# A change to a kernel

A Trainium2 kernel in raw Bass. Each change is traced through the code before it is run; then its result is given, and at the end why.

## The inputs

From the reference program:

~~~python
D_MODEL = 1024
BATCH = 1
SEQ = 256
DEPTH = 2
GRID_W = 64
CTX_LEN = 256
N_EVEN = (DEPTH + 1) // 2
N_ODD = DEPTH // 2
N_MOD = 6
NORM_EPS = 1e-6
ROPE_BASE = 10000.0
Q_BLOCK = 128
NEG_INF = -1e30
A_GROUPS = 4
A_GROUP_DIM = 128
A_WIDTH = A_GROUPS * A_GROUP_DIM
CHUNK = 128
B_HEADS = 4
B_HEAD_DIM = 64
B_WIDTH = B_HEADS * 2 * B_HEAD_DIM
EVEN_IN = 2 * A_WIDTH + 3 * B_WIDTH
C_HEADS = 8
C_HEAD_DIM = 64
C_WIDTH = C_HEADS * C_HEAD_DIM
WIN_H = 8
WIN_W = 16
D_HEADS = 4
D_NOPE = 64
D_ROPE = 32
D_VDIM = 128
Q_LORA = 256
KV_LORA = 128
D_WIDTH = D_HEADS * D_VDIM
ODD_IN = 3 * C_WIDTH + Q_LORA + KV_LORA + D_ROPE
MIX_WIDTH = A_WIDTH + B_WIDTH
D_FF = 2816
N_EXPERTS = 8
TOP_K = 2
D_FF_EXPERT = 3584
kernel_name = 'hybrid_diffusion_trunk'
~~~

The reference program's inputs, by name, type and shape:

~~~text
x: float32 [1, 256, 1024]
c: float32 [1, 1024]
ctx: float32 [1, 256, 1024]
c_ctx: float32 [1024]
w_mod: float32 [2, 1024, 6144]
b_mod: float32 [2, 6144]
norm_g: float32 [2, 4, 1024]
ev_w_in: float32 [1, 1024, 2560]
ev_w_out: float32 [1, 1024, 1024]
sgu_w: float32 [1, 4, 128, 128]
sgu_b: float32 [1, 4, 128]
sgu_g: float32 [1, 512]
diff_lq1: float32 [1, 64]
diff_lk1: float32 [1, 64]
diff_lq2: float32 [1, 64]
diff_lk2: float32 [1, 64]
diff_subln_g: float32 [1, 128]
ffn_w1: float32 [1, 1024, 2816]
ffn_w3: float32 [1, 1024, 2816]
ffn_w2: float32 [1, 2816, 1024]
od_w_in: float32 [1, 1024, 1952]
od_w_out: float32 [1, 1024, 1024]
na_rpb: float32 [1, 8, 15, 31]
mla_gq: float32 [1, 256]
mla_w_uq: float32 [1, 256, 384]
mla_gkv: float32 [1, 128]
mla_w_ukv: float32 [1, 128, 768]
router_w: float32 [1, 1024, 8]
moe_w1: float32 [1, 8, 1024, 3584]
moe_w3: float32 [1, 8, 1024, 3584]
moe_w2: float32 [1, 8, 3584, 1024]
~~~

## The kernel

This version passes the check below. Parts that the changes do not touch are left out, as marked.

~~~python
import math
import numpy as np
import concourse.bass as bass
from concourse import mybir
from contextlib import ExitStack
F32 = mybir.dt.float32
F32R = mybir.dt.float32r
I32 = mybir.dt.int32
U32 = mybir.dt.uint32
ALU = mybir.AluOpType
ACT = mybir.ActivationFunctionType
AX = mybir.AxisListType.X
P = 128
D = 1024
KT = D // P
CTX = 256
TOK = 512
# ... lines 18 to 27 left out
OD_IN = 1952
FF = 2816
FT = FF // P
NE = 8
FFE = 3584
JE = FFE // 512
UNIT = 2048
NRAW = 6
NSPLIT = 2
NSP_E = 3
# ... lines 38 to 44 stand in the diff
    i = np.arange(P)
# ... lines 46 to 56 left out
    start = np.clip(q - WIN_W // 2, 0, GRID - WIN_W)
# ... lines 58 to 63 stand in the diff
        inv = (1.0 / (np.float32(10000.0) ** (np.arange(n, dtype=np.float32) / np.float32(n)))).astype(np.float32)
# ... lines 65 to 72 left out
    return c, tab.reshape(P, 4 * SEQ)
# ... lines 74 to 106 stand in the diff
    for j in range(1, JE):
        order += [("a", j), ("b", j), ("d", j - 1)]
    return order + [("d", JE - 1)]
ORDER = expert_order()
NU = 2 * len(ORDER)
def trunk(nc, w, out):
    ctx = ExitStack()
    with ctx:
        def sb(name, shape, dt=F32):
            return ctx.enter_context(nc.sbuf_tensor(name, shape, dt))
        sems = {}
        def S(name):
            if name not in sems:
                sems[name] = ctx.enter_context(nc.semaphore(name))
            return sems[name]
        RAW = sb("raw_weights", [P, NRAW, UNIT])
        SPH = sb("split_high", [P, NSPLIT, UNIT], F32R)
        SPL = sb("split_low", [P, NSPLIT, UNIT], F32R)
        X = sb("residual", [P, KT, TOK])
        HH = sb("h_high", [P, KT, TOK], F32R)
        HL = sb("h_low", [P, KT, TOK], F32R)
        Y = sb("y", [P, KT, TOK])
        CON = sb("constants", [P, C_ALL])
        TAB = sb("angles", [P, 4, SEQ])
        IDR = sb("ident_r", [P, P], F32R)
# ... lines 132 to 137 stand in the diff
        OVS = ExitStack()
# ... lines 139 to 145 left out
        PS = [ctx.enter_context(nc.psum_tensor(f"bank{i}", [P, 512], F32)) for i in range(8)]
        ident, ones = CON[:, C_ID:C_ID + P], CON[:, C_ONE:C_ONE + P]
# ... lines 148 to 157 left out
        PB = Y[:, 0:4, :]
# ... lines 159 to 163 left out
        G = ov(0, FT * 512, FT, 512)
# ... lines 165 to 171 left out
        UNITS = weight_units(w)
# ... lines 173 to 182 stand in the diff
            elif kind == "latent":
                latent_at = r
                release.append(("mla_full", 12))
            else:
# ... lines 187 to 194 stand in the diff
            g = u % NSP_E
            if g < NSPLIT:
                return SPH[:, g, :], SPL[:, g, :]
# ... lines 198 to 202 left out
        def norm(name, nt, src, width, dim, ready, scratch=(SQ, RS)):
# ... lines 204 to 208 left out
        N = {
            "n0": norm("n0", KT, xs(0), TOK, D, ("x_in", lambda t: t + 1)),
            "n1": norm("n1", KT, ys(0), TOK, D, ("y_evac0", lambda t: t + 1)),
            "n2": norm("n2", KT, xs(0), TOK, D, ("n1_res", lambda t: t + 1)),
            "n3": norm("n3", KT, ys(0), TOK, D, ("ffn_evac", lambda t: KT)),
            "n4": norm("n4", KT, xs(0), TOK, D, ("n3_res", lambda t: t + 1)),
# ... lines 215 to 226 left out
        for i, name in enumerate(NORMS):
            N[name]["tiles_before"], N[name]["index"] = tiles, i
# ... lines 229 to 250 stand in the diff
            ins.then_inc(S("vector_step"), 1)
            dve.wait_ge(S("vector_step"), own_steps[0])
        def dve_rstd(dve, n):
            dve.wait_ge(*norm_root(n["name"]))
# ... lines 255 to 258 left out
        def dve_modulate(dve, n, c0, full=False):
            nt, wd = n["nt"], n["width"]
# ... lines 261 to 263 left out
                dve.tensor_tensor(TMP[:, t % 2, :wd], n["src"](t), RS[:, :wd], ALU.mult)\
# ... lines 265 to 274 left out
        def act_modulate(act, n, l, which, c0, full=False):
            a, sh = mod_vectors(l, which)
            nt, wd = n["nt"], n["width"]
# ... lines 278 to 289 left out
        def dve_residual(dve, n, l, which, c0):
            gg = VEC[:, l, 2 * which + 1]
            nt, wd = n["nt"], n["width"]
            def tmp(t):
                dve.tensor_tensor(TMP[:, t % 2, :wd], n["src"](t), RS[:, :wd], ALU.mult)\
# ... lines 295 to 307 left out
        def act_split(act, s):
            r = split_at[s]
            act.wait_ge(S(f"raw{r % NRAW}"), need[r])
            if s >= NSPLIT:
                act.wait_ge(*unit_used(s - NSPLIT))
            act.activation(SPH[:, s % NSPLIT, :], raw_of(r), ACT.Copy).then_inc(S("split_high_done"), 1)
        def dve_split(dve, s):
# ... lines 315 to 330 stand in the diff
            for j in range(2):
                if free[j] is not None:
                    pe.wait_ge(*free[j])
                parts = 1 if kind == "f" else 2
                for q in range(parts):
                    for k in range(KT):
                        if hready is not None and j == 0 and q == 0:
                            pe.wait_ge(S(hready), k + 1)
                        if kind == "f":
                            a = slice(256 * k + offs[j], 256 * k + offs[j] + P)
                            m = three(pe, banks[j][:, :TOK - c0], hi[:, a], lo[:, a], HH[:, k, c0:TOK],
                                      HL[:, k, c0:TOK], k == 0, k == KT - 1)
                        else:
                            tt = 2 * j + q
                            a, b = slice(P * tt, P * tt + P), slice(256 * k, 256 * k + 256)
                            m = three(pe, banks[j][:, 256 * q:256 * q + 256], HH[:, k, a], HL[:, k, a],
                                      hi[:, b], lo[:, b], k == 0, k == KT - 1)
# ... lines 348 to 371 stand in the diff
            return dve.scalar_tensor_tensor(VEC[:, l, which], MOD[:, l, m:m + 8, :], plus_one, g, ALU.add, ALU.mult)
        att0 = []
# ... lines 374 to 396 left out
        def pe_attention(pe, a, units, between=None):
            for i in range(len(units) + 2):
                if i < len(units):
                    u = units[i]
                    if i >= 2:
                        pe.wait_ge(S(f"exp{a}"), i - 1)
                    for m in range(len(u["q"])):
                        last = pe.matmul(PS[2 * (i % 2) + m][:, :P * u["nk"]], u["q"][m], u["k"][m],
                                         start=True, stop=True)
                    last.then_inc(S(f"scores{a}"), 1)
                if between is not None:
                    between(i)
                if 1 <= i <= len(units):
                    u = units[i - 1]
                    pe.wait_ge(S(f"prob{a}"), i)
                    if i >= 2:
                        pe.wait_ge(S(f"pt{a}"), i - 1)
                    for kt in range(u["nk"]):
                        last = pe.transpose(PS[4][:, P * kt:P * kt + P], PB[:, 2 * ((i - 1) % 2), P * kt:P * kt + P],
                                            ident)
                    last.then_inc(S(f"ptrans{a}"), 1)
                if i >= 2:
                    u = units[i - 2]
                    pe.wait_ge(S(f"pt{a}"), i - 1)
                    if i >= 3:
                        pe.wait_ge(S(f"o_evac{a}"), i - 2)
                    for kt in range(u["nk"]):
                        last = pe.matmul(PS[5][u["o"], :P], u["v"][kt], PT[:, i % 2, P * kt:P * kt + P],
                                         start=(kt == 0), stop=(kt == u["nk"] - 1))
                    last.then_inc(S(f"o{a}"), 1)
        def act_attention(act, a, units):
            for i in range(len(units) + 2):
                if i < len(units):
# ... lines 430 to 434 left out
                    for m in range(len(u["q"])):
                        src = PB[:, 2 * (i % 2), :n] if u["bias"] else PS[2 * (i % 2) + m][:, :n]
# ... lines 437 to 519 left out
        def dve_rope(dve, l):
            for i, (x, r, c, s) in enumerate(ropes(l)):
# ... lines 522 to 529 left out
                dve.tensor_tensor(x, t1, t2, ALU.add).then_inc(S(f"roped{l}"), 1)
        block = ctx.enter_context(nc.Block())
        @block.sync
        def _(sp):
            sp.dma_start(CON[:, :], w["consts"]).then_inc(S("consts_in"), 16)
# ... lines 535 to 544 left out
            sp.dma_start(OV[V_SUB:V_SUB + 1, P:2 * P], w["diff_subln_g"]).then_inc(S("rows_in"), 16)
# ... lines 546 to 552 stand in the diff
                        dst = dst.rearrange("p (k n) -> p k n", k=shape[0])
                    sp.dma_start(dst, src).then_inc(S(f"raw{r % NRAW}"), 16)
            def expert_load(b, e, u):
                kind, j = ORDER[u // 2]
                i = u % 2
                if kind == "d":
                    src = w["moe_w2"][0][e].rearrange("(k p) n -> p k n", p=P)[:, 4 * j + 2 * i:4 * j + 2 * i + 2, :]
                    dst = RAW[:, u % NRAW, :].rearrange("p (k n) -> p k n", k=2)
                else:
                    m = w["moe_w1" if kind == "a" else "moe_w3"][0][e].rearrange("(k p) n -> p k n", p=P)
                    src = m[:, 4 * i:4 * i + 4, 512 * j:512 * j + 512]
                    dst = RAW[:, u % NRAW, :].rearrange("p (k n) -> p k n", k=4)
                sp.dma_start(dst, src).then_inc(S(f"eraw{u % NRAW}"), 16)
            def experts(b):
                g0 = b * NE * NU
                for u in range(NRAW):
                    if b == 0:
                        sem, v = release[len(UNITS) - NRAW + (u - len(UNITS)) % NRAW]
# ... lines 571 to 583 left out
            for r in range(len(UNITS)):
                if r >= NRAW:
                    sem, v = release[r - NRAW]
# ... lines 587 to 598 left out
        def _(pool):
            pool.dma_start(Y[:, 0:4, :].rearrange("p (t f) n -> p t (f n)", t=2),
                           w["ctx"][0].rearrange("(t p) d -> p t d", p=P)).then_inc(S("tokens_in"), 16)
            pool.dma_start(Y[:, 4:8, :].rearrange("p (t f) n -> p t (f n)", t=2),
                           w["x"][0].rearrange("(t p) d -> p t d", p=P)).then_inc(S("tokens_in"), 16)
            for i, k in enumerate(("diff_lq1", "diff_lk1", "diff_lq2", "diff_lk2")):
# ... lines 605 to 612 stand in the diff
                if i >= 2:
# ... lines 614 to 626 left out
                pool.tensor_tensor(b, b, neg, ALU.add).then_inc(S("bias_ready"), 1)
        @block.scalar
        def _(act):
            act.wait_ge(S("consts_in"), 16)
            act.activation(IDR[:, :], ident, ACT.Copy).then_inc(S("ident_r"), 1)
# ... lines 632 to 650 stand in the diff
                    elif s < 4:
# ... lines 652 to 654 left out
                    elif s < 8:
                        act.activation(QK[:, 2 * (s - 4) + j, :], b[:, :], ACT.Copy).then_inc(S("ev_evac"), 1)
# ... lines 657 to 664 left out
            for g in range(4):
# ... lines 666 to 672 stand in the diff
                    act.wait_ge(S("squares_used"), N[f"sub{h - 2}"]["tiles_before"] + 1)
                act_squares(act, n)
                act_root(act, n)
# ... lines 676 to 715 stand in the diff
            act_squares(act, N["n3"])
            act_root(act, N["n3"])
# ... lines 718 to 728 stand in the diff
                    elif s < 4:
                        act.activation(KC[:, 2 * (s - 2) + j, :], b[:, :], ACT.Copy).then_inc(S("od_evac"), 1)
# ... lines 731 to 734 left out
                    elif s == 6:
                        act.activation(CQ[:, j, :], b[:, :SEQ], ACT.Copy).then_inc(S("od_evac"), 1)
                    elif j == 0:
                        act.activation(CKV, b[:, :], ACT.Copy).then_inc(S("od_evac"), 1)
# ... lines 739 to 745 left out
            for i in range(12):
                act.wait_ge(S("mla_full"), i + 1)
                b = PS[i % 2]
                if i < 4:
                    act.activation(QD[0:96, i, :], b[0:96, :SEQ], ACT.Copy).then_inc(S("mla_evac"), 1)
                elif i < 8:
# ... lines 752 to 765 stand in the diff
            act_squares(act, N["n6"])
            act_root(act, N["n6"])
            act_modulate(act, N["n6"], 1, 1, 256, full=True)
            for i in range(4):
                act.wait_ge(S("htok_full"), i + 1)
                t, f = i // 2, i % 2
                act.activation(HTH[:, t, 512 * f:512 * f + 512], PS[i][:, :], ACT.Copy).then_inc(S("htok_high"), 1)
            act.wait_ge(S("top_diff"), 1)
            act.activation(RT[:, 64:66], RT[:, 66:68], ACT.Exp).then_inc(S("top_exp"), 1)
            def experts(b):
                g0 = b * NE * NU
                for i in range(4):
                    act.wait_ge(S("pt_full"), 4 * b + i + 1)
                    act.activation(MPT[:, 2 * i:2 * i + 2, :], PS[i][:, :].rearrange("p (e n) -> p e n", e=2),
                                   ACT.Copy).then_inc(S("mpt_done"), 1)
# ... lines 781 to 789 left out
                with act.Fori(0, NE) as e:
                    for i, (kind, j) in enumerate(ORDER):
# ... lines 792 to 798 left out
                        kind, j = ORDER[i - 1]
# ... lines 800 to 810 left out
                    for c in range(2):
                        act.wait_ge(S("yg"), e * 2 + (2 * NE * b + c + 1))
                        act.activation(YEH[:, 512 * c:512 * c + 512],
                                       YG[:, 2 * c:2 * c + 2, :].rearrange("p a n -> p a n") if False else
                                       YG[:, 2 * c:2 * c + 2, :], ACT.Copy).then_inc(S("ye_high"), 1)
# ... lines 816 to 821 left out
            for i in range(4):
                act.wait_ge(S("out_full"), i + 1)
                act.activation(OUTT[:, i // 2, 512 * (i % 2):512 * (i % 2) + 512], PS[i][:, :], ACT.Copy)\
# ... lines 825 to 830 stand in the diff
            dve.tensor_copy(BM[:, :], PS[0][:, 0:96]).then_inc(S("cols_done"), 1)
# ... lines 832 to 845 left out
            for f in range(KT):
                dve.wait_ge(S("x_full"), f + 1)
# ... lines 848 to 862 stand in the diff
                        last = dve.bn_stats(Y[:, 5, 8 * t:8 * t + 6], SV[:, t, :])
# ... lines 864 to 869 left out
                if s == 5:
                    dve.wait_ge(S("sgu_std"), 1)
                    link(dve, dve.reciprocal(SM[:, 40:44], SM[:, 36:40]))
                    for t in range(TT):
# ... lines 874 to 888 stand in the diff
                if g >= 2:
                    dve.wait_ge(S("sgu_out"), g - 1)
                bias = SBB[:, P * g:P * g + P].rearrange("p (o n) -> p o n", o=1).to_broadcast([P, TT, P])
# ... lines 892 to 897 left out
                dve.wait_ge(S("sgu_high"), g + 1)
# ... lines 899 to 905 stand in the diff
                dve.scalar_tensor_tensor(OUN[:, h, :], OUN[:, h, :], SM[:, 24:25], n["rs"], ALU.mult, ALU.mult)\
                   .then_inc(S("sub_out"), 1)
            for h in range(4):
# ... lines 909 to 948 stand in the diff
            dve_rstd(dve, N["n3"])
            dve.wait_ge(S("ffn_evac"), 8)
            dve_residual(dve, N["n3"], 0, 1, 0)
# ... lines 952 to 959 stand in the diff
                for t in range(tiles):
# ... lines 961 to 970 stand in the diff
# ... lines 971 to 982 left out
            dve.wait_ge(S("direct_used"), len(direct_at))
# ... lines 984 to 1023 left out
            def experts(b):
# ... lines 1025 to 1048 left out
                with dve.Fori(0, NE) as e:
                    for i, (kind, j) in enumerate(ORDER):
# ... lines 1051 to 1057 left out
                        kind, j = ORDER[i - 1]
# ... lines 1059 to 1096 left out
        def _(pe):
            pe.wait_ge(S("consts_in"), 16)
            pe.wait_ge(S("rows_in"), 8 * 16)
            pe.transpose(PS[0][:, 0:96], OV[0:96, 0:P], CON[0:96, C_ID:C_ID + 96]).then_inc(S("cols_full"), 1)
# ... lines 1101 to 1104 left out
            for f in range(KT):
                if f >= 2:
                    pe.wait_ge(S("x_in"), f - 1)
                for t in range(TT):
                    c = f * P
                    src = Y[:, 2 * t:2 * t + 2, :].rearrange("p f n -> p (f n)")[:, c:c + P]
                    last = pe.transpose(PS[f % 2][:, P * t:P * t + P], src, ident)
                last.then_inc(S("x_full"), 1)
            pe.wait_ge(S("raw0"), need[0])
# ... lines 1114 to 1131 stand in the diff
            pe.wait_ge(S("ev_evac"), 20)
            for g in range(4):
# ... lines 1134 to 1137 left out
                                     start=True, stop=True)
# ... lines 1139 to 1170 stand in the diff
                    k = 2 * d + r
                    pe.wait_ge(S("gk_low"), k + 1)
                    for m in range(8):
                        a = slice(D * r + P * m, D * r + P * m + P)
                        last = three(pe, PS[m][:, :], hi[:, a], lo[:, a], HH[:, k % 4, :], HL[:, k % 4, :],
                                     k == 0, k == FT - 1)
                    last.then_inc(S("gk_used"), 1)
            pe.wait_ge(S("ffn_evac"), 8)
# ... lines 1179 to 1192 stand in the diff
            for i in range(12):
                if i == 0:
                    pe.wait_ge(S("latent"), 1)
                if i == 4:
                    pe.wait_ge(S("latent"), 2)
# ... lines 1198 to 1213 left out
# ... lines 1214 to 1224 stand in the diff
            r = direct_at[-1]
            pe.wait_ge(S(f"raw{r % NRAW}"), need[r])
            rw = raw_of(r)[:, 0:64].rearrange("p (k n) -> p k n", k=KT)
            pe.wait_ge(S("n6_h"), KT)
# ... lines 1229 to 1232 left out
            last.then_inc(S("direct_used"), 1)
# ... lines 1234 to 1250 left out
            def experts(b):
# ... lines 1252 to 1283 left out
                def up(e, i, xkind, j):
# ... lines 1285 to 1297 left out
                def turn(e, j):
# ... lines 1299 to 1302 left out
                    for k in range(4):
                        src = g[:, k // 2, P * (k % 2):P * (k % 2) + P]
                        last = pe.transpose(PS[6][:, P * k:P * k + P], src, ident)
                    last.then_inc(S("gt_full"), 1)
                def down(e, i, j):
# ... lines 1308 to 1361 left out
            for i in range(4):
                pe.wait_ge(S("n7_res"), 4 * (i % 2) + 4)
                for k in range(4):
                    src = X[:, 4 * (i % 2) + k, CTX + P * (i // 2):CTX + P * (i // 2) + P]
# ... lines 1366 to 1386 left out
~~~

## The check

Each version is built for the chip and then run in the instruction-level simulator with its race detector on. The run must end, and the outputs must be finite and agree with the reference within bounds. A version can fail by a data race, a semaphore race, a deadlock, NaN or inf, wrong values, a read of memory that it has not written, or a refusal by the build. The simulator fills memory that was never written with NaN and refuses most reads of bytes that still belong to an earlier tile. The race detector takes semaphore waits and drains, with what follows from them, as order. Queue order serves between TensorE's matmuls and transposes, except in the row-tile case below; on another engine it does not order a compute instruction's write after an earlier compute instruction's read, whatever the distance. It also counts as data races, when nothing orders them, two engines on one PSUM bank and 32-partition quadrant, reads included; two matmuls from different row tiles of one tiling mode into one bank and quadrant; and two Pool instructions in which different Q7 cores both read or both write the same 16 partitions, the cores being counted from each operand's start partition. A wait on an engine's compute instruction covers its earlier compute instructions. Most reads of SBUF or PSUM bytes last written under another tensor's name are refused, padding included.

## Change 1, to the kernel above

~~~diff
--- before.py
+++ after.py
@@ -38,7 +38,8 @@
 CAP = 128
 LAM_INIT = 0.8 - 0.6 * math.exp(-0.3 * 0)
 C_ID, C_ONE, C_R0, C_R1, C_TRI, C_IOTA, C_MASK, C_NEG = 0, 128, 256, 384, 480, 608, 736, 800
-C_ALL = 864
+C_SEL = 864
+C_ALL = 896
 V_NG, V_C, V_GQ, V_GKV, V_SUB, V_SG, V_ALL = 0, 64, 80, 82, 83, 84, 88
 def constants():
     c = np.zeros((P, C_ALL), np.float32)
@@ -58,6 +59,8 @@
     inside = (k[None, :] >= start[:, None]) & (k[None, :] < start[:, None] + WIN_W)
     c[:, C_MASK:C_MASK + GRID] = inside
     c[:, C_NEG:C_NEG + GRID] = np.where(inside, 0.0, -1e30)
+    for r in range(64):
+        c[r, C_SEL + 2 * (r % 16) + (r // 16) % 2] = 1.0
     t = np.arange(SEQ)
     def angles(dim):
         n = dim // 4
@@ -74,33 +77,28 @@
 def weight_units(w):
     def cols(m, c0, n=256):
         return [(0, (KT, n), m.rearrange("(k p) n -> p k n", p=P)[:, :, c0:c0 + n])]
-    def mod(l, m):
-        return "direct", cols(w["w_mod"][l], 256 * m)
-    units = [("direct", [(0, (4, P), w["sgu_w"][0].rearrange("g p q -> p g q"))])]
-    units += [mod(0, m) for m in range(8)]
+    def mods(l, m0, m1):
+        return [("split", f"mod{l}", cols(w["w_mod"][l], 256 * m)) for m in range(m0, m1)]
+    units = [("direct", "sgu", [(0, (4, P), w["sgu_w"][0].rearrange("g p q -> p g q"))])]
+    units += mods(0, 0, 8)
     for s in range(10):
-        units.append(("split", cols(w["ev_w_in"][0], 256 * s)))
-        if s < 8:
-            units += [mod(0, 8 + 2 * s), mod(0, 9 + 2 * s)]
-    units += [mod(1, m) for m in range(24)]
-    units += [("split", cols(w["ev_w_out"][0], 256 * s)) for s in range(4)]
+        units.append(("split", "ev", cols(w["ev_w_in"][0], 256 * s)))
+        units += mods(0, 8 + 2 * s, min(10 + 2 * s, 24))
+    units += [("split", "evo", cols(w["ev_w_out"][0], 256 * s)) for s in range(4)]
     for s in range(FT // 2):
-        units += [("split", cols(w["ffn_w1"][0], 256 * s)), ("split", cols(w["ffn_w3"][0], 256 * s))]
+        units += [("split", "up", cols(w["ffn_w1"][0], 256 * s)), ("split", "up", cols(w["ffn_w3"][0], 256 * s))]
+        units += mods(1, s, min(s + 1, 8))
     down = w["ffn_w2"][0].rearrange("(k p) n -> p k n", p=P)
-    units += [("split", [(0, (2, D), down[:, 2 * s:2 * s + 2, :])]) for s in range(FT // 2)]
+    units += [("split", "down", [(0, (2, D), down[:, 2 * s:2 * s + 2, :])]) for s in range(FT // 2)]
     od = w["od_w_in"][0]
-    units += [("split", cols(od, 256 * s)) for s in range(7)]
-    units.append(("split", cols(od, OD_IN - 256)))
-    units.append(("latent", [(0, (2, 384), w["mla_w_uq"][0].rearrange("(k p) n -> p k n", p=P)),
-                             (768, (768,), w["mla_w_ukv"][0])]))
-    units += [("split", cols(w["od_w_out"][0], 256 * s)) for s in range(4)]
-    units.append(("direct", [(0, (KT, NE), w["router_w"][0].rearrange("(k p) n -> p k n", p=P))]))
+    for s in range(8):
+        units.append(("split", "od", cols(od, min(256 * s, OD_IN - 256))))
+        units += mods(1, 8 + 2 * s, 10 + 2 * s)
+    units.append(("latent", "latent", [(0, (2, 384), w["mla_w_uq"][0].rearrange("(k p) n -> p k n", p=P)),
+                                       (768, (768,), w["mla_w_ukv"][0])]))
+    units += [("split", "odo", cols(w["od_w_out"][0], 256 * s)) for s in range(4)]
+    units.append(("direct", "router", [(0, (KT, NE), w["router_w"][0].rearrange("(k p) n -> p k n", p=P))]))
     return units
-S_EV, S_EVO = 0, 10
-S_UP, S_DOWN = S_EVO + 4, S_EVO + 4 + FT
-S_OD = S_DOWN + FT // 2
-S_ODO = S_OD + 8
-S_END = S_ODO + 4
 NORMS = ["n0", "sub0", "sub1", "sub2", "sub3", "n1", "n2", "n3", "n4", "cq", "ckv", "n5", "n6", "n7"]
 def expert_order():
     order = [("a", 0), ("b", 0)]
@@ -132,6 +130,9 @@
         BM = sb("b_mod_cols", [P, 96])
         VC = sb("vector_cols", [P, V_ALL])
         SC = sb("silu_c", [P, KT, 2])
+        SCR = sb("silu_c_halves", [P, 4 * KT + P], F32R)
+        MROW = sb("mod_row_buffers", [36, 512])
+        MT = sb("mod_tiles", [64, 2, P])
         MOD = sb("modulation", [P, 2, 48, 2])
         VEC = sb("affine", [P, 2, 4, KT, 2])
         SM = sb("small", [P, 64])
@@ -173,10 +174,15 @@
         need, count = [], [0] * NRAW
         release, ns, nd = [], 0, 0
         split_at, direct_at = [], []
-        for r, (kind, parts) in enumerate(UNITS):
+        of = {}
+        full_after = []
+        for r, (kind, stage, parts) in enumerate(UNITS):
             count[r % NRAW] += 16 * len(parts)
             need.append(count[r % NRAW])
             if kind == "split":
+                of.setdefault(stage, []).append(ns)
+                full_after.append((full_after[-1] if ns else 0)
+                                  + (0 if stage == "down" else 1 if stage[:3] == "mod" else 2))
                 ns += 1
                 split_at.append(r)
                 release.append(("split_low_done", ns))
@@ -187,8 +193,16 @@
                 nd += 1
                 direct_at.append(r)
                 release.append(("direct_used", nd))
-        assert ns == S_END
-        raw_base = list(count)
+        stage_of = [UNITS[r][1] for r in split_at]
+        def run(stage):
+            s, last, out_, i = of[stage][0], of[stage][-1], [], 0
+            while s <= last or (s < ns and stage_of[s][:3] == "mod"):
+                mod = stage_of[s][:3] == "mod"
+                out_.append((s, None if mod else i))
+                i += not mod
+                s += 1
+            return out_
+        mod_index = {s: i for i, s in enumerate(of["mod0"] + of["mod1"])}
         def raw_of(r):
             return RAW[:, r % NRAW, :]
         def esplit(u):
@@ -229,22 +243,25 @@
             tiles += N[name]["nt"]
         def norm_root(name):
             return S("norm_root"), N[name]["index"] + 1
+        def act_square(act, n, t):
+            act.wait_ge(S(n["ready"][0]), n["ready"][1](t))
+            if t >= 2:
+                act.wait_ge(S("squares_used"), n["tiles_before"] + t - 1)
+            act.activation(n["sq"][:, t % 2, :n["width"]], n["src"](t), ACT.Square).then_inc(S("squares"), 1)
         def act_squares(act, n):
             for t in range(n["nt"]):
-                act.wait_ge(S(n["ready"][0]), n["ready"][1](t))
-                if t >= 2:
-                    act.wait_ge(S("squares_used"), n["tiles_before"] + t - 1)
-                act.activation(n["sq"][:, t % 2, :n["width"]], n["src"](t), ACT.Square)\
-                   .then_inc(S("squares"), 1)
+                act_square(act, n, t)
         def act_root(act, n):
             act.wait_ge(S("squares_used"), n["tiles_before"] + n["nt"])
             act.activation(n["rs"][:, :n["width"]], PS[6][:, :n["width"]], ACT.Sqrt,
                            bias=SM[:, 0:1], scale=1.0 / n["dim"]).then_inc(S("norm_root"), 1)
+        def pe_sum(pe, n, t):
+            pe.wait_ge(S("squares"), n["tiles_before"] + t + 1)
+            pe.matmul(PS[6][:, :n["width"]], ones, n["sq"][:, t % 2, :n["width"]],
+                      start=(t == 0), stop=(t == n["nt"] - 1)).then_inc(S("squares_used"), 1)
         def pe_sums(pe, n):
             for t in range(n["nt"]):
-                pe.wait_ge(S("squares"), n["tiles_before"] + t + 1)
-                pe.matmul(PS[6][:, :n["width"]], ones, n["sq"][:, t % 2, :n["width"]],
-                          start=(t == 0), stop=(t == n["nt"] - 1)).then_inc(S("squares_used"), 1)
+                pe_sum(pe, n, t)
         own_steps = [0]
         def link(dve, ins):
             own_steps[0] += 1
@@ -315,16 +332,23 @@
             dve.wait_ge(S("split_high_done"), s + 1)
             dve.tensor_tensor(SPL[:, s % NSPLIT, :], raw_of(split_at[s]), SPH[:, s % NSPLIT, :].bitcast(F32),
                               ALU.subtract).then_inc(S("split_low_done"), 1)
+        def upto(eng, one):
+            at = [0]
+            def to(s):
+                while at[0] <= min(s, ns - 1):
+                    one(eng, at[0])
+                    at[0] += 1
+            return to
         def three(pe, ps, wh, wl, xh, xl, first, last):
             pe.matmul(ps, wh, xh, start=first, stop=False)
             pe.matmul(ps, wh, xl, start=False, stop=False)
             return pe.matmul(ps, wl, xh, start=False, stop=last)
         def bank_full(s, j):
-            return S("bank_full"), 2 * (s if s < S_DOWN else s - FT // 2) + j + 1
+            return S("bank_full"), full_after[s] - 1 + j
         def unit_used(s):
-            if S_DOWN <= s < S_OD:
-                return S("gk_used"), 2 * (s - S_DOWN) + 2
-            return bank_full(s, 1)
+            if s in of["down"]:
+                return S("gk_used"), 2 * of["down"].index(s) + 2
+            return S("bank_full"), full_after[s]
         def gemm_unit(pe, s, kind, c0, banks, free, hready=None, offs=(0, 128)):
             hi, lo = SPH[:, s % NSPLIT, :], SPL[:, s % NSPLIT, :]
             pe.wait_ge(S("split_low_done"), s + 1)
@@ -348,24 +372,44 @@
                 if j == 0:
                     m.then_inc(S("bank_full"), 1)
             m.then_inc(S("bank_full"), 1)
-        def mod_unit(pe, d, l, m):
-            r = direct_at[d]
-            pe.wait_ge(S(f"raw{r % NRAW}"), need[r])
-            for j in range(2):
-                c = 96 * l + 4 * m + 2 * j
-                for k in range(KT):
-                    a = 256 * k + 128 * j
-                    last = pe.matmul(PS[7][:, c:c + 2], raw_of(r)[:, a:a + P], SC[:, k, :],
-                                     start=(k == 0), stop=(k == KT - 1))
-            last.then_inc(S("direct_used"), 1)
-        def dve_mod(dve, step, l, m0, m1):
-            n = m1 - m0
-            dve.tensor_tensor(MOD[:, l, m0:m1, :],
-                              PS[7][:, 96 * l + 2 * m0:96 * l + 2 * m1].rearrange("p (m v) -> p m v", v=2),
-                              BM[:, 48 * l + m0:48 * l + m1].rearrange("p (m o) -> p m o", o=1)
-                              .to_broadcast([P, n, 2]),
-                              ALU.add).then_inc(S("mod_evac"), 1)
-            dve.wait_ge(S("mod_evac"), step)
+        def pe_mod(pe, s):
+            i = mod_index[s]
+            if i % 2 == 0 and i >= 2:
+                pe.wait_ge(S("mod_rows"), i // 2)
+            pe.wait_ge(S("split_low_done"), s + 1)
+            o = PS[7][:, 256 * (i % 2):256 * (i % 2) + 256]
+            for k in range(KT):
+                for half in (SPH, SPL):
+                    last = pe.matmul(o, SCR[:, 4 * k:4 * k + P], half[:, s % NSPLIT, 256 * k:256 * k + 256],
+                                     start=(k == 0 and half is SPH), stop=(k == KT - 1 and half is SPL))
+            last.then_inc(S("bank_full"), 1)
+        def act_mod(act, s):
+            i = mod_index[s]
+            if i % 2 == 0:
+                return
+            n = i // 2
+            act.wait_ge(*unit_used(s))
+            if n >= 2:
+                act.wait_ge(S("mod_moved"), 64 * (n - 1))
+            act.activation(MROW[32 * (n % 2):32 * (n % 2) + 4, :], PS[7][0:4, :], ACT.Copy).then_inc(S("mod_rows"), 1)
+        def pool_mod(pool, n):
+            pool.wait_ge(S("mod_rows"), n + 1)
+            if n >= 8 and n % 4 == 0:
+                pool.wait_ge(S("mod_full"), n // 4 - 1)
+            for r in range(4):
+                pool.dma_start(MT[16 * r + 4 * (n % 4):16 * r + 4 * (n % 4) + 4, (n // 4) % 2, :],
+                               MROW[32 * (n % 2) + r:32 * (n % 2) + r + 1, :].rearrange("r (m c) -> r m c", m=4)).then_inc(S("mod_moved"), 16)
+        def pe_mod_third(pe, t):
+            pe.wait_ge(S("mod_moved"), 64 * 4 * (t + 1))
+            pe.matmul(PS[6][:, 0:32], MT[0:64, t % 2, :], CON[0:64, C_SEL:C_SEL + 32],
+                      start=True, stop=True).then_inc(S("mod_full"), 1)
+        def dve_mod_third(dve, t):
+            l, m0 = t // 3, 16 * (t % 3)
+            dve.wait_ge(S("mod_full"), t + 1)
+            dve.tensor_tensor(MOD[:, l, m0:m0 + 16, :], PS[6][:, 0:32].rearrange("p (m v) -> p m v", v=2),
+                              BM[:, 48 * l + m0:48 * l + m0 + 16].rearrange("p (m o) -> p m o", o=1)
+                              .to_broadcast([P, 16, 2]), ALU.add).then_inc(S("mod_evac"), 1)
+            dve.wait_ge(S("mod_evac"), t + 1)
         def dve_affine(dve, l, which, plus_one, m):
             g = VC[:, V_NG + 8 * (4 * l + which):V_NG + 8 * (4 * l + which) + 8]\
                 .rearrange("p (m o) -> p m o", o=1).to_broadcast([P, KT, 2])
@@ -546,7 +590,7 @@
             sp.dma_start(OV[V_SG:V_SG + 4, P:2 * P], w["sgu_g"][0].rearrange("(m p) -> m p", p=P))\
               .then_inc(S("rows_in"), 16)
             def load(r):
-                for off, shape, src in UNITS[r][1]:
+                for off, shape, src in UNITS[r][2]:
                     n = int(np.prod(shape))
                     dst = raw_of(r)[:, off:off + n]
                     if len(shape) == 2:
@@ -605,8 +649,12 @@
                 pool.dma_start(OV[:, 256 + 64 * i:320 + 64 * i], bass.AP(w[k].tensor, 0, [[0, P], [1, 64]]))\
                     .then_inc(S("lambda_in"), 16)
             pool.dma_start(TAB[:, :, :].rearrange("p a b -> p (a b)"), w["angles"]).then_inc(S("angles_in"), 16)
+            for n in range(4):
+                pool_mod(pool, n)
             pool.wait_ge(S("x_in"), KT)
             pool.dma_start(SBB, bass.AP(w["sgu_b"].tensor, 0, [[0, P], [1, 512]])).then_inc(S("sgu_b_in"), 16)
+            for n in range(4, 24):
+                pool_mod(pool, n)
             pool.wait_ge(S("n4_hl"), KT)
             for i in range(NB_):
                 h, qb = att1[i]["bias"]
@@ -632,19 +680,29 @@
             act.wait_ge(S("cols_done"), 2)
             act.activation(SC[:, :, 0], VC[:, V_C:V_C + 8], ACT.Silu)
             act.activation(SC[:, :, 1], VC[:, V_C + 8:V_C + 16], ACT.Silu).then_inc(S("silu_c"), 1)
+            act.wait_ge(S("silu_c"), 1)
+            act.wait_ge(S("halves_clear"), 1)
+            act.activation(SCR[:, 0:4 * KT].rearrange("p (k c) -> p k c", c=4)[:, :, 0:2], SC[:, :, :], ACT.Copy)\
+               .then_inc(S("silu_high"), 1)
+            to = upto(act, act_split)
+            to(0)
             act.wait_ge(S("lam_dots"), 1)
             act.activation(SM[:, 4:6], SM[:, 2:4], ACT.Exp).then_inc(S("lam_exp"), 1)
-            act_split(act, S_EV)
             act.wait_ge(S("eps"), 1)
-            act_squares(act, N["n0"])
+            for s in range(8):
+                to(s + 1)
+                act_mod(act, s)
+                act_square(act, N["n0"], s)
             act_root(act, N["n0"])
             act.wait_ge(S("affine"), 1)
             act_modulate(act, N["n0"], 0, 0, 0)
-            for s in range(10):
-                if s + 1 < 10:
-                    act_split(act, S_EV + s + 1)
+            for g, s in run("ev"):
+                to(g + 1)
+                if s is None:
+                    act_mod(act, g)
+                    continue
                 for j in range(2):
-                    act.wait_ge(*bank_full(S_EV + s, j))
+                    act.wait_ge(*bank_full(g, j))
                     b = PS[j]
                     if s < 2:
                         act.activation(U[:, 2 * s + j, :], b[:, :], ACT.Gelu_apprx_tanh).then_inc(S("ev_evac"), 1)
@@ -666,7 +724,6 @@
                 act.wait_ge(S("sgu_out"), g + 1)
                 act.activation(HH[:, g, :], U[:, g, :], ACT.Copy).then_inc(S("sgu_high"), 1)
             act_attention(act, 0, att0)
-            act_split(act, S_EVO)
             for h in range(4):
                 n = N[f"sub{h}"]
                 if h >= 2:
@@ -676,40 +733,38 @@
             for h in range(4):
                 act.wait_ge(S("sub_out"), h + 1)
                 act.activation(HH[:, 4 + h, :], OUN[:, h, :], ACT.Copy).then_inc(S("sub_high"), 1)
-            for s in range(4):
-                if s + 1 < 4:
-                    act_split(act, S_EVO + s + 1)
+            for g, s in run("evo"):
+                to(g + 1)
                 for j in range(2):
-                    act.wait_ge(*bank_full(S_EVO + s, j))
+                    act.wait_ge(*bank_full(g, j))
                     act.activation(Y[:, 2 * s + j, :], PS[j][:, :], ACT.Copy).then_inc(S("y_evac0"), 1)
-            act_split(act, S_UP)
             act_squares(act, N["n1"])
             act_root(act, N["n1"])
             act_squares(act, N["n2"])
             act_root(act, N["n2"])
             act_modulate(act, N["n2"], 0, 1, 0)
-            for s in range(FT):
-                if s + 1 < FT:
-                    act_split(act, S_UP + s + 1)
+            for g, s in run("up"):
+                to(g + 1)
+                if s is None:
+                    act_mod(act, g)
+                    continue
                 if s % 2 == 0:
                     p = s // 2
                     for j in range(2):
-                        act.wait_ge(*bank_full(S_UP + s, j))
+                        act.wait_ge(*bank_full(g, j))
                         if p >= 2:
                             act.wait_ge(S("g_done"), 2 * (p - 2) + j + 1)
-                        act.activation(Y[:, 2 * (p % 2) + j, :], PS[4 * (p % 2) + j][:, :], ACT.Silu)\
+                        act.activation(Y[:, 2 * (p % 2) + j, :], PS[(4 * p + j) % 6][:, :], ACT.Silu)\
                            .then_inc(S("silu_done"), 1)
-            act_split(act, S_DOWN)
             for k in range(FT):
                 act.wait_ge(S("g_done"), k + 1)
                 if k == 0:
-                    act.wait_ge(*unit_used(S_DOWN - 1))
+                    act.wait_ge(*unit_used(of["up"][-1]))
                 if k >= 4:
                     act.wait_ge(S("gk_used"), k - 3)
                 act.activation(HH[:, k % 4, :], G[:, k, :], ACT.Copy).then_inc(S("gk_high"), 1)
-                if k % 2 == 1 and k // 2 + 1 < FT // 2:
-                    act_split(act, S_DOWN + k // 2 + 1)
-            act_split(act, S_OD)
+                if k % 2 == 1:
+                    to(of["down"][k // 2] + 1)
             act.wait_ge(S("gk_used"), FT)
             for m in range(4):
                 act.activation(Y[:, m, :], PS[m][:, :], ACT.Copy).then_inc(S("ffn_evac"), 1)
@@ -718,11 +773,13 @@
             act_squares(act, N["n4"])
             act_root(act, N["n4"])
             act_modulate(act, N["n4"], 1, 0, 0)
-            for s in range(8):
-                if s + 1 < 8:
-                    act_split(act, S_OD + s + 1)
+            for g, s in run("od"):
+                to(g + 1)
+                if s is None:
+                    act_mod(act, g)
+                    continue
                 for j in range(2):
-                    act.wait_ge(*bank_full(S_OD + s, j))
+                    act.wait_ge(*bank_full(g, j))
                     b = PS[j]
                     if s < 2:
                         act.activation(QC[:, 2 * s + j, :], b[:, :SEQ], ACT.Copy).then_inc(S("od_evac"), 1)
@@ -752,14 +809,12 @@
                     act.activation(KD[0:64, i - 4, :], b[0:64, :], ACT.Copy).then_inc(S("mla_evac"), 1)
                 else:
                     act.activation(VD[:, i - 8, :], b[:, :], ACT.Copy).then_inc(S("mla_evac"), 1)
-            act.wait_ge(*unit_used(S_ODO - 1))
+            act.wait_ge(*unit_used(of["odo"][0] - 1))
             act_attention(act, 1, att1)
-            act_split(act, S_ODO)
-            for s in range(4):
-                if s + 1 < 4:
-                    act_split(act, S_ODO + s + 1)
+            for g, s in run("odo"):
+                to(g + 1)
                 for j in range(2):
-                    act.wait_ge(*bank_full(S_ODO + s, j))
+                    act.wait_ge(*bank_full(g, j))
                     act.activation(Y[:, 2 * s + j, 256:512], PS[j][:, :SEQ], ACT.Copy).then_inc(S("y_evac1"), 1)
             act_squares(act, N["n5"])
             act_root(act, N["n5"])
@@ -825,6 +880,7 @@
                    .then_inc(S("out_ready"), 1)
         @block.vector
         def _(dve):
+            dve.memset(SCR[:, :].bitcast(F32), 0.0).then_inc(S("halves_clear"), 1)
             link(dve, dve.memset(SM[:, :], 0.0))
             dve.memset(SM[:, 0:1], EPS).then_inc(S("eps"), 1)
             dve.wait_ge(S("cols_full"), 2)
@@ -848,15 +904,20 @@
                 dve.tensor_copy(X[:, f, :], PS[f % 2][:, :]).then_inc(S("x_in"), 1)
             dve.wait_ge(S("direct_used"), 1)
             dve.tensor_copy(WST, PS[2][:, :]).then_inc(S("wst"), 1)
-            dve_split(dve, S_EV)
-            dve.wait_ge(S("direct_used"), 9)
-            dve_mod(dve, 1, 0, 0, 16)
+            dve.wait_ge(S("silu_high"), 1)
+            scr = SCR[:, 0:4 * KT].rearrange("p (k c) -> p k c", c=4)
+            dve.tensor_tensor(scr[:, :, 2:4], SC[:, :, :], scr[:, :, 0:2].bitcast(F32), ALU.subtract)\
+               .then_inc(S("silu_low"), 1)
+            to = upto(dve, dve_split)
+            to(8)
+            dve_mod_third(dve, 0)
             dve_affine(dve, 0, 0, 1.0, 8).then_inc(S("affine"), 1)
             dve_rstd(dve, N["n0"])
             dve_modulate(dve, N["n0"], 0)
-            for s in range(10):
-                if s + 1 < 10:
-                    dve_split(dve, S_EV + s + 1)
+            for g, s in run("ev"):
+                to(g + 1)
+                if s == 6:
+                    dve_mod_third(dve, 1)
                 if s == 4:
                     dve.wait_ge(S("ev_evac"), 8)
                     for t in range(TT):
@@ -874,15 +935,14 @@
                         last = dve.tensor_scalar(SV[:, t, :], SV[:, t, :], Y[:, 5, 64 + 2 * t:65 + 2 * t],
                                                  SM[:, 40 + t:41 + t], ALU.subtract, ALU.mult)
                     last.then_inc(S("sgu_v"), 1)
-            dve.wait_ge(S("direct_used"), 25)
-            dve_mod(dve, 2, 0, 16, 48)
+            dve_mod_third(dve, 2)
             dve_affine(dve, 0, 1, 0.0, 16)
             dve_affine(dve, 0, 2, 1.0, 32)
             dve_affine(dve, 0, 3, 0.0, 40).then_inc(S("affine"), 1)
             dve.wait_ge(S("angles_in"), 16)
             dve_rope(dve, 0)
             dve.wait_ge(S("sgu_b_in"), 16)
-            dve.wait_ge(*unit_used(S_EV + 9))
+            dve.wait_ge(*unit_used(of["ev"][-1]))
             for g in range(4):
                 t1 = Y[:, 4 + g % 2, :]
                 dve.wait_ge(S("sgu_full"), g + 1)
@@ -899,7 +959,6 @@
                 dve.tensor_tensor(HL[:, g, :], U[:, g, :], HH[:, g, :].bitcast(F32), ALU.subtract)\
                    .then_inc(S("mix0"), 1)
             dve_attention(dve, 0, att0)
-            dve_split(dve, S_EVO)
             for h in range(4):
                 n = N[f"sub{h}"]
                 dve_rstd(dve, n)
@@ -909,40 +968,31 @@
                 dve.wait_ge(S("sub_high"), h + 1)
                 dve.tensor_tensor(HL[:, 4 + h, :], OUN[:, h, :], HH[:, 4 + h, :].bitcast(F32), ALU.subtract)\
                    .then_inc(S("mix0"), 1)
-            dve.wait_ge(S("direct_used"), 49)
-            dve_mod(dve, 3, 1, 0, 48)
-            dve_affine(dve, 1, 0, 1.0, 8)
-            dve_affine(dve, 1, 1, 0.0, 16)
-            dve_affine(dve, 1, 2, 1.0, 32)
-            dve_affine(dve, 1, 3, 0.0, 40).then_inc(S("affine"), 1)
-            dve.wait_ge(S("affine"), 3)
-            for s in range(3):
-                dve_split(dve, S_EVO + s + 1)
-            dve_split(dve, S_UP)
+            to(of["evo"][-1] + 1)
             dve_rstd(dve, N["n1"])
             dve_residual(dve, N["n1"], 0, 0, 0)
             dve.wait_ge(S("n1_res"), KT)
             dve_rstd(dve, N["n2"])
             dve_modulate(dve, N["n2"], 0)
-            for s in range(FT):
-                if s + 1 < FT:
-                    dve_split(dve, S_UP + s + 1)
-                if s % 2 == 1:
+            for g, s in run("up"):
+                to(g + 1)
+                if s is not None and s % 2 == 1:
                     p = s // 2
                     for j in range(2):
-                        dve.wait_ge(*bank_full(S_UP + s, j))
+                        dve.wait_ge(*bank_full(g, j))
                         dve.wait_ge(S("silu_done"), 2 * p + j + 1)
-                        dve.tensor_tensor(G[:, 2 * p + j, :], PS[4 * (p % 2) + 2 + j][:, :],
+                        dve.tensor_tensor(G[:, 2 * p + j, :], PS[(4 * p + 2 + j) % 6][:, :],
                                           Y[:, 2 * (p % 2) + j, :], ALU.mult).then_inc(S("g_done"), 1)
-            dve_split(dve, S_DOWN)
+                if s == 19:
+                    dve_mod_third(dve, 3)
+                    dve_affine(dve, 1, 0, 1.0, 8).then_inc(S("affine"), 1)
             dve.wait_ge(S("g_done"), FT)
             for k in range(FT):
                 dve.wait_ge(S("gk_high"), k + 1)
                 dve.tensor_tensor(HL[:, k % 4, :], G[:, k, :], HH[:, k % 4, :].bitcast(F32), ALU.subtract)\
                    .then_inc(S("gk_low"), 1)
-                if k % 2 == 1 and k // 2 + 1 < FT // 2:
-                    dve_split(dve, S_DOWN + k // 2 + 1)
-            dve_split(dve, S_OD)
+                if k % 2 == 1:
+                    to(of["down"][k // 2] + 1)
             dve.wait_ge(S("gk_used"), FT)
             for m in range(4, 8):
                 dve.tensor_copy(Y[:, m, :], PS[m][:, :]).then_inc(S("ffn_evac"), 1)
@@ -952,8 +1002,10 @@
             dve.wait_ge(S("n3_res"), KT)
             dve_rstd(dve, N["n4"])
             dve_modulate(dve, N["n4"], 0)
-            for s in range(7):
-                dve_split(dve, S_OD + s + 1)
+            for g, s in run("od"):
+                to(g + 1)
+                if s == 6:
+                    dve_mod_third(dve, 4)
             for name, gain, tiles in (("cq", V_GQ, 2), ("ckv", V_GKV, 1)):
                 n = N[name]
                 dve_rstd(dve, n)
@@ -961,10 +1013,14 @@
                     last = dve.scalar_tensor_tensor(n["src"](t), n["src"](t), VC[:, gain + t:gain + t + 1],
                                                     n["rs"][:, :n["width"]], ALU.mult, ALU.mult)
                 last.then_inc(S("latent"), 1)
+            dve_mod_third(dve, 5)
+            dve_affine(dve, 1, 1, 0.0, 16)
+            dve_affine(dve, 1, 2, 1.0, 32)
+            dve_affine(dve, 1, 3, 0.0, 40).then_inc(S("affine"), 1)
+            dve.wait_ge(S("affine"), 4)
             dve_rope(dve, 1)
             dve_attention(dve, 1, att1)
-            for s in range(4):
-                dve_split(dve, S_ODO + s)
+            to(ns - 1)
             dve_rstd(dve, N["n5"])
             dve_residual(dve, N["n5"], 1, 0, 256)
             dve.wait_ge(S("n5_res"), KT)
@@ -1114,18 +1170,21 @@
             for g in range(4):
                 last = pe.transpose(PS[2][:, P * g:P * g + P], raw_of(0)[:, P * g:P * g + P], ident)
             last.then_inc(S("direct_used"), 1)
-            pe.wait_ge(S("silu_c"), 1)
-            for m in range(8):
-                mod_unit(pe, 1 + m, 0, m)
-            pe_sums(pe, N["n0"])
-            pe.wait_ge(S("mod_evac"), 1)
-            for s in range(10):
+            pe.wait_ge(S("silu_low"), 1)
+            for s in range(8):
+                pe_mod(pe, s)
+                pe_sum(pe, N["n0"], s)
+            pe.wait_ge(*norm_root("n0"))
+            pe_mod_third(pe, 0)
+            for g, s in run("ev"):
+                if s is None:
+                    pe_mod(pe, g)
+                    continue
+                if s in (6, 9):
+                    pe_mod_third(pe, 1 if s == 6 else 2)
                 kind = "t" if s in (2, 3, 8, 9) else "f"
                 free = [(S("ev_evac"), 2 * s - 1 + j) if s else None for j in range(2)]
-                gemm_unit(pe, S_EV + s, kind, 0, PS, free, "n0_hl" if s == 0 else None)
-                if s < 8:
-                    mod_unit(pe, 9 + 2 * s, 0, 8 + 2 * s)
-                    mod_unit(pe, 10 + 2 * s, 0, 9 + 2 * s)
+                gemm_unit(pe, g, kind, 0, PS, free, "n0_hl" if s == 0 else None)
             pe_rope(pe, 0, lambda i: (S("ev_evac"), 9 + i))
             pe.wait_ge(S("sgu_v"), 1)
             pe.wait_ge(S("wst"), 1)
@@ -1139,32 +1198,34 @@
                 last.then_inc(S("sgu_full"), 1)
             pe.wait_ge(S("roped0"), 8)
             pe.wait_ge(S("sgu_mixed"), 4)
-            pe.wait_ge(S("mod_evac"), 2)
-            def layer1_modulation(i):
-                for m in range(2 * i, min(2 * i + 2, 24)):
-                    mod_unit(pe, 25 + m, 1, m)
-            pe_attention(pe, 0, att0, layer1_modulation)
+            pe.wait_ge(S("mod_evac"), 3)
+            pe_attention(pe, 0, att0)
             for h in range(4):
                 if h >= 1:
                     pe.wait_ge(*norm_root(f"sub{h - 1}"))
                 pe_sums(pe, N[f"sub{h}"])
-            for s in range(4):
+            for g, s in run("evo"):
                 free = [(S("y_evac0"), 2 * s - 1 + j) if s else None for j in range(2)]
-                gemm_unit(pe, S_EVO + s, "f", 0, PS, free, "mix0" if s == 0 else None)
+                gemm_unit(pe, g, "f", 0, PS, free, "mix0" if s == 0 else None)
             pe_sums(pe, N["n1"])
             pe.wait_ge(*norm_root("n1"))
             pe_sums(pe, N["n2"])
-            pe.wait_ge(S("mod_evac"), 3)
-            for s in range(FT):
-                p, v = s // 2, s % 2
+            for g, s in run("up"):
+                if s is None:
+                    pe_mod(pe, g)
+                    continue
+                if s == 18:
+                    pe_mod_third(pe, 3)
                 free = [None, None]
-                if p >= 2:
-                    free = [(S("g_done"), 2 * (p - 2) + j + 1) for j in range(2)]
-                gemm_unit(pe, S_UP + s, "f", 0, PS[4 * (p % 2) + 2 * v:4 * (p % 2) + 2 * v + 2], free,
-                          "n2_hl" if s == 0 else None)
+                for j in range(2):
+                    f = 2 * s + j - 6
+                    if f >= 0:
+                        free[j] = (S("g_done" if f // 2 % 2 else "silu_done"), 2 * (f // 4) + f % 2 + 1)
+                gemm_unit(pe, g, "f", 0, [PS[(2 * s + j) % 6] for j in range(2)], free, "n2_hl" if s == 0 else None)
+            pe.wait_ge(S("mod_evac"), 4)
             pe.wait_ge(S("g_done"), FT)
             for d in range(FT // 2):
-                s = S_DOWN + d
+                s = of["down"][d]
                 hi, lo = SPH[:, s % NSPLIT, :], SPL[:, s % NSPLIT, :]
                 pe.wait_ge(S("split_low_done"), s + 1)
                 for r in range(2):
@@ -1179,14 +1240,22 @@
             pe_sums(pe, N["n3"])
             pe.wait_ge(*norm_root("n3"))
             pe_sums(pe, N["n4"])
-            for s in range(8):
+            for g, s in run("od"):
+                if s is None:
+                    pe_mod(pe, g)
+                    continue
+                if s == 6:
+                    pe_mod_third(pe, 4)
                 kind, c0 = ("t", 0) if s in (4, 5) else ("f", 256 if s in (0, 1, 6) else 0)
                 free = [(S("od_evac"), 2 * s - 1 + j) if s else None for j in range(2)]
-                gemm_unit(pe, S_OD + s, kind, c0, PS, free, "n4_hl" if s == 0 else None,
+                gemm_unit(pe, g, kind, c0, PS, free, "n4_hl" if s == 0 else None,
                           offs=(96, 128) if s == 7 else (0, 128))
+            pe.wait_ge(S("mod_evac"), 5)
             pe_sums(pe, N["cq"])
             pe.wait_ge(*norm_root("cq"))
             pe_sums(pe, N["ckv"])
+            pe.wait_ge(*norm_root("ckv"))
+            pe_mod_third(pe, 5)
             r = latent_at
             pe.wait_ge(S(f"raw{r % NRAW}"), need[r])
             uq, ukv = raw_of(r)[:, 0:768].rearrange("p (k n) -> p k n", k=2), raw_of(r)[:, 768:1536]
@@ -1214,11 +1283,12 @@
             pe_rope(pe, 1, lambda i: (S("mla_evac"), 12))
             pe.wait_ge(S("roped1"), 8)
             pe_attention(pe, 1, att1)
-            for s in range(4):
+            for g, s in run("odo"):
                 free = [(S("y_evac1"), 2 * s - 1 + j) if s else None for j in range(2)]
                 if s == 0:
                     pe.wait_ge(S("o_evac1"), len(att1))
-                gemm_unit(pe, S_ODO + s, "f", 256, PS, free)
+                gemm_unit(pe, g, "f", 256, PS, free)
+            pe.wait_ge(S("mod_evac"), 6)
             pe_sums(pe, N["n5"])
             pe.wait_ge(*norm_root("n5"))
             pe_sums(pe, N["n6"])
~~~

### Trace

1. Hunks in order.
- Constants: `C_SEL` = 864, `C_ALL` = 896, a 0/1 selector on 64 rows.
- `weight_units`: modulation weights become split units, interleaved with the stages; the `S_*` constants go.
- Buffers: `SCR` (160 fp32r columns), `MROW` [36, 512], `MT` [64, 2, 128].
- Bookkeeping: `of`, `full_after`, `run`, `mod_index`.
- Norm helpers are split per tile.
- `upto`, new `bank_full`/`unit_used`; `pe_mod` (PS[7]), `act_mod`, `pool_mod`, `pe_mod_third` (PS[6]), `dve_mod_third`; semaphores mod_rows, mod_moved, mod_full, mod_evac.
- Load index [2]; Pool moves 0..3, then 4..23.
- ACT, DVE and PE loops follow `run`; the up stage uses PS[0..5] modulo 6; the affine for layer 1 is split in two.

2. Unit numbering. mod0 takes units 0..7, ev with 16 mods 8..33, evo 34..37, up with 8 mods 38..67, down 68..78, od with 16 mods 79..102, odo 103..106. So ns = 107. With sgu, latent and router there are 110 units; the old list also has 59 + 50 + 1 = 110, so the ring phase at the experts is unchanged. `direct_at` has two entries and direct_used reaches 2.

3. Does the count of bank_full agree? A mod unit increments once, a gemm unit twice, down not at all. `full_after[s] - 1 + j` gives the first and second increments of a gemm unit, and `full_after[s]` its end. For unit 8 that is 9 and 10, after eight mods. The trailing two od mods are included by the `while` in `run`. It agrees.

4. Is `SCR` written before the read? The memset increments halves_clear, ACT waits on it and writes columns 4k, 4k+1; DVE waits on silu_high and writes 4k+2, 4k+3; PE waits on silu_low. The last stationary slice is 28:156, inside 160. Rows 0..3 of the output are hi v0, hi v1, lo v0, lo v1. The 124 later columns only make unused rows. The selector maps partition 16r + m to column 2m + r%2, so high and low are summed per v. Values agree.

5. PS[7]. `pe_mod` i = 0 and 1 fill the two halves; the second `start=True` clears only bits, so the first half's finished data stays. ACT waits `unit_used(s)` for odd i, and PE at i = 2 waits mod_rows >= 1. At i = 24, 12. Down writes PS[7] only after mod_evac 4, which needs moves 12..15 and so ACT's sixteenth read. Closed by `pe.wait_ge(S("mod_evac"), 4)`.

6. PS[6]. Third 0 follows norm_root n0. Third 1's write follows n0_hl, hence DVE's read. Before third 2, PE has passed gemm s = 8, whose split_low_done comes after DVE's third 1. Third 3 follows n2_hl, third 4 follows the n4 root, third 5 the ckv root with mod_evac 5 earlier. The bank that `pe_rope` and the sgu matmuls use is left out.

7. The up banks. Flat f = 2s + j uses bank f%6 and waits for f-6. For s = 3, j = 0: f-6 = 0, silu_done 1, which is the reader of PS[0]. For s = 4: f-6 = 2, g_done 1, the DVE reader of bank 2. For s = 21, j = 1: f-6 = 37, silu_done 20. These match ACT's `(4 * p + j) % 6` and DVE's `(4 * p + 2 + j) % 6`.

8. Is there a cycle at the start? ACT splits s+1, which needs mod s-1 done; PE's mod s needs low s, which DVE gives in `to(8)`; PE's sum s needs ACT's square s. For s = 7 ACT splits 8 after mod 6. Third 0 needs moves 0..3, and Pool issues those before its x_in wait. At ev s = 6 PE needs moves 0..7; mods up to i = 19 have been issued before. At od s = 6 it needs moves through 19, and mods up to i = 43 precede. No cycle shows.

9. `MROW` reuse. Move n is four DMAs, each `.then_inc(S("mod_moved"), 16)`, all on one semaphore. ACT before filling n waits `S("mod_moved"), 64 * (n - 1)`. Take n = 2: the threshold is 64, meant as "move 0 has finished". Is move 1 able to be in flight? Pool's only waits are mod_rows >= 1 for move 0 and mod_rows >= 2 for move 1; ACT has raised mod_rows to 2 before it reaches n = 2. Pool never waits on mod_moved. So eight DMAs, 128 in all, can be outstanding, and 64 can be reached by a mixture of both moves.

10. Does queue order help? The Trainium skill's page "DMA: Bandwidth & Descriptors" says two DMAs through the same engine are not ordered, and that when two in flight share a semaphore a wait can pass early through the later one's engine increments. So `act.activation(MROW[0:4, :]...)` for n = 2 may overwrite rows that move 0 still reads. The weights, by contrast, use one semaphore per slot, `raw{r % NRAW}`, with each reload behind the release.

11. PE's waits on the same semaphore. Third 0 waits 256: move 4 needs mod_rows 5, from mods 8 and 9 that PE issues after third 0, so this one is exact. Third 1 waits 512 at ev s = 6; by then mods through i = 19 are issued, so mod_rows can be 10, and moves 8 and 9 can be in flight (move 8 asks only mod_full >= 1). Again different increments can meet it. Third 3 at up s = 18 is exact, since 16 moves exist.

12. `MT` reuse: move 8 waits mod_full >= 1, move 12 >= 2; slot t%2 is free then. Each DMA gives [4, 128] from a [1, 4, 128] row view: 512 elements both ways, partition only in dim 0 on each side. Whether the builder insists on equal ranks is not shown.

13. Space. Growth is 640 + 2048 + 1024 + 128 bytes, 3840 in all; the overlay's size and lines 139 to 145 are left out, so no total can be formed. Operands are legal: fp32 `MT` with 64 rows against `CON`, ACT reading PSUM and writing partitions from 0 or 32.

14. Removed waits. `affine` 3 on DVE is replaced by a wait for 4 before layer 1's later vectors; the intervening handshakes with ACT cover the layer 0 ones. mod_evac 3 before attention remains.

15. Weighing: the arithmetic, banks and counts hold. The fault met first is ACT's wait at n = 2 on mod_moved, which increments of two unordered moves can meet; the overwrite of `MROW` follows from the same wait. The forecast is a semaphore race. The remaining chance of passing rests on the detector treating the Pool queue's DMAs as completing in order, or on unseen ordering.

Verdict before the run: it fails with a semaphore race (chance of passing: 27 in 100).

### Result

The version failed with a semaphore race.

~~~text
SemaphoreRace: Activation (I-1435) waits for semaphore $126 mod_moved >= 64, which can be met by Pool (I-1148) (incremented it to 16), Pool (I-1149) (incremented it to 32), Pool (I-1150) (incremented it to 48), Pool (I-1151) (incremented it to 64) and also by Pool (I-1153) (incremented it to 80), Pool (I-1154) (incremented it to 96), Pool (I-1155) (incremented it to 112), Pool (I-1156) (incremented it to 128): on hardware the wait may pass after either.
~~~

## Trying a fix

Step 9 found it: the message's wait for mod_moved >= 64 is ACT's before fill 2; 16 to 64 come from move 0, 80 to 128 from move 1, both in flight. Each `MROW` half needs its own count; step 11's `pe_mod_third` wait has the same slip.

~~~diff
--- before.py
+++ after.py
@@ -391,5 +391,5 @@
             act.wait_ge(*unit_used(s))
             if n >= 2:
-                act.wait_ge(S("mod_moved"), 64 * (n - 1))
+                act.wait_ge(S(f"mod_moved{n % 2}"), 64 * (n // 2))
             act.activation(MROW[32 * (n % 2):32 * (n % 2) + 4, :], PS[7][0:4, :], ACT.Copy).then_inc(S("mod_rows"), 1)
         def pool_mod(pool, n):
@@ -399,7 +399,8 @@
             for r in range(4):
                 pool.dma_start(MT[16 * r + 4 * (n % 4):16 * r + 4 * (n % 4) + 4, (n // 4) % 2, :],
-                               MROW[32 * (n % 2) + r:32 * (n % 2) + r + 1, :].rearrange("r (m c) -> r m c", m=4)).then_inc(S("mod_moved"), 16)
+                               MROW[32 * (n % 2) + r:32 * (n % 2) + r + 1, :].rearrange("r (m c) -> r m c", m=4)).then_inc(S(f"mod_moved{n % 2}"), 16)
         def pe_mod_third(pe, t):
-            pe.wait_ge(S("mod_moved"), 64 * 4 * (t + 1))
+            for h in range(2):
+                pe.wait_ge(S(f"mod_moved{h}"), 64 * 2 * (t + 1))
             pe.matmul(PS[6][:, 0:32], MT[0:64, t % 2, :], CON[0:64, C_SEL:C_SEL + 32],
                       start=True, stop=True).then_inc(S("mod_full"), 1)
~~~

Move n needs mod_rows n + 1, raised after ACT waited for every earlier move of that half, so no later increment can fill a count. For third 1 each half counts 256; moves 8 and 9 follow ACT's waits for those same 256. The order of moves is unchanged, so no new cycle appears. One more semaphore is used. The main risk is a second fault behind this one, such as the left-out bank of `pe_rope` near PS[6]. Chance of passing: 77 in 100.

The patched version passed the check.

The pass confirms that a count per `MROW` half ends the reported race. The bank of `pe_rope`, a guess at left-out lines, raised no error. The patched version was not run on a chip. The patch cures the fault: two moves may still be in flight, and only one more semaphore is spent. The `pe_mod_third` hunk was never run alone, so its need rests on the code.

## Why change 1 failed

The Trainium skill's page "DMA: Bandwidth & Descriptors" gives the rule: transfers in flight on one semaphore can fill each other's count. Before the change no such count existed: PE put the modulation columns straight into PS[7], and DVE waited on `direct_used`. A chip would likely be harmed too: ACT could overwrite rows 0 to 3 while move 0 still reads them (not run).

The trace in hindsight. The forecast was right, and steps 9 and 10 decided it. Step 11's second fault, third 1's wait for 512, follows from the code though the message does not name it; the patched version lacks it. Step 11 passed over third 4: at od s = 6 it waits for 1280, 20 moves, while mods up to i = 43 allow `mod_rows` 22, so that wait had the same fault. The patch mends it in the same lines.

Recounted and correct: 107 split units, 110 in all, `f-6 = 37` with `silu_done` 20, and 3840 bytes. Step 14, "mod_evac 3 before attention remains", is false: that wait was for 2 and became 3, since layer 0 is now evacuated in three thirds. Its "intervening handshakes" was asserted, not traced, and its wait for `affine` 4 comes before the reads of layer 1's later vectors, after the `dve_affine` calls that write them.

Steps 6 and 13 left banks and space to left-out lines, and step 12 left the rank question open; the pass settles those for the build and simulator only.

To carry over. When several DMAs share one completion semaphore and an engine waits for an intermediate count, check each DMA that the count leaves out. If it is ordered neither after the wait nor after the increments that the wait counts, its increments can stand in for theirs, and the count does not identify the earlier DMAs. Holding the later DMA back cures this, and so does a semaphore per slot where each slot's next DMA already follows a wait for its last one, as here.
